# A change to a kernel

A Trainium2 kernel in Tile for eight cores. Each change is traced through the code before it is run; then its result is given, and at the end why.

## The inputs

From the reference program:

~~~python
D_MODEL = 2048
BATCH = 1
SEQ = 256
DEPTH = 1
MEM_LEN = 256
D_ATTN = D_MODEL // 2
D_POOL = D_MODEL - D_ATTN
DIFF_HEAD_DIM = 128
N_DIFF_HEADS = D_ATTN // (2 * DIFF_HEAD_DIM)
D_IN = 3 * D_ATTN + D_POOL
POOL_WINDOWS = (2, 4, 8, 16)
N_POOL_GROUPS = len(POOL_WINDOWS)
POOL_GROUP_DIM = D_POOL // N_POOL_GROUPS
N_XATTN_HEADS = 4
XATTN_HEAD_DIM = D_MODEL // N_XATTN_HEADS
D_FF = -(-8 * D_MODEL // (3 * 256)) * 256
Q_BLOCK = 128
EPS = 1e-6
NEG_INF = -1e30
kernel_name = "hymba_diffattn_pool_hybrid"
_drawn_inputs = setup_float32
def setup_float32(seed: int = 0) -> dict:
    key = jax.random.key(0)
    ks = jax.random.split(key, 24)
    def nrm(k, shape, s):
        return jax.random.normal(k, shape, jnp.float32) * s
    def gain(k, shape):
        return 1.0 + 0.02 * jax.random.normal(k, shape, jnp.float32)
    return {
        "x": nrm(ks[0], (BATCH, SEQ, D_MODEL), 1.0),
        "mem": nrm(ks[1], (BATCH, MEM_LEN, D_MODEL), 1.0),
        "norm_mix": gain(ks[2], (DEPTH, D_MODEL)),
        "w_in": nrm(ks[3], (DEPTH, D_MODEL, D_IN), D_MODEL ** -0.5),
        "lambda_q1": nrm(ks[4], (DEPTH, DIFF_HEAD_DIM), 0.1),
        "lambda_k1": nrm(ks[5], (DEPTH, DIFF_HEAD_DIM), 0.1),
        "lambda_q2": nrm(ks[6], (DEPTH, DIFF_HEAD_DIM), 0.1),
        "lambda_k2": nrm(ks[7], (DEPTH, DIFF_HEAD_DIM), 0.1),
        "subln": gain(ks[8], (DEPTH, 2 * DIFF_HEAD_DIM)),
        "pool_w": nrm(ks[9], (DEPTH, N_POOL_GROUPS, POOL_GROUP_DIM, POOL_GROUP_DIM), POOL_GROUP_DIM ** -0.5),
        "pool_scale": gain(ks[10], (DEPTH, D_POOL)),
        "w_o": nrm(ks[11], (DEPTH, D_MODEL, D_MODEL), D_MODEL ** -0.5),
        "norm_xattn": gain(ks[12], (DEPTH, D_MODEL)),
        "norm_mem": gain(ks[13], (DEPTH, D_MODEL)),
        "wq_x": nrm(ks[14], (DEPTH, D_MODEL, D_MODEL), D_MODEL ** -0.5),
        "wkv_x": nrm(ks[15], (DEPTH, D_MODEL, 2 * D_MODEL), D_MODEL ** -0.5),
        "wo_x": nrm(ks[16], (DEPTH, D_MODEL, D_MODEL), D_MODEL ** -0.5),
        "norm_ffn": gain(ks[17], (DEPTH, D_MODEL)),
        "w_gate": nrm(ks[18], (DEPTH, D_MODEL, D_FF), D_MODEL ** -0.5),
        "w_up": nrm(ks[19], (DEPTH, D_MODEL, D_FF), D_MODEL ** -0.5),
        "w_down": nrm(ks[20], (DEPTH, D_FF, D_MODEL), D_FF ** -0.5),
        "norm_final": gain(ks[21], (D_MODEL,)),
    }
def setup_float32(seed=0):
    import zlib
    import numpy as np
    out = dict(_drawn_inputs(seed))
    spreads = {}
    factors = {'norm_mix': 2.795,
     'lambda_q1': 7.738,
     'subln': 6.254,
     'pool_scale': 5.693,
     'norm_xattn': 8.0,
     'norm_mem': 8.0,
     'norm_ffn': 4.758,
     'norm_final': 2.764}
    for name, (base, spread) in spreads.items():
        noise = np.random.default_rng([zlib.crc32(name.encode()), seed]).standard_normal(out[name].shape)
        drawn = base * np.exp(spread * noise) if base else spread * noise
        out[name] = __import__('jax').numpy.asarray(drawn.astype(out[name].dtype))
    for name, factor in factors.items():
        out[name] = (out[name] * factor).astype(out[name].dtype)
    return out
def setup_inputs():
    return {k: jnp.asarray(v).astype(jnp.bfloat16) for k, v in setup_float32(0).items()}
~~~

## The kernel

This version passes the check below.

~~~python
import math
import numpy as np
import ml_dtypes
from concourse import mybir
import concourse.bass as bass
from concourse.libnrt import logical_to_physical_core_id
GROUP = [list(range(8))]
EPS = 1e-6
ALL = ("core_a", "core_b", "hbm")
AF = mybir.ActivationFunctionType
OP = mybir.AluOpType
AX = mybir.AxisListType
ET = mybir.EngineType
def input_shard_spec():
    return {
        "x": (None, None, ALL),
        "mem": (None, None, ALL),
        "norm_mix": (None, ALL),
        "norm_mem": (None, ALL),
        "norm_xattn": (None, ALL),
        "norm_ffn": (None, ALL),
        "norm_final": (ALL,),
        "wq_x": (None, None, ALL),
        "w_o": (None, None, ALL),
        "wo_x": (None, None, ALL),
        "w_gate": (None, None, ALL),
        "w_up": (None, None, ALL),
        "w_down": (None, None, ALL),
    }
def _consts():
    out = np.zeros((8, 128, 258), np.float32)
    outh = np.zeros((8, 128, 256), np.float32)
    a = np.arange(128)
    for r in range(8):
        h, j = r // 2, r % 2
        wl = (2, 4, 8, 16)[h]
        own = j * 128 + a
        for i in range(2):
            keys = i * 128 + a
            m = np.where(keys[None, :] <= own[:, None], 0.0, -1e30)
            out[r, :, i * 128:(i + 1) * 128] = m
            t = own[None, :]
            s = keys[:, None]
            cnt = np.minimum(t + 1, wl)
            A = np.where((s <= t) & (s > t - wl), 1.0 / cnt, 0.0) - (s == t)
            outh[r, :, i * 128:(i + 1) * 128] = A
        out[r, :, 256] = 1.0 - j
        out[r, :, 257] = j
    return out.astype(ml_dtypes.bfloat16), outh.astype(np.float16)
def kernel(tc, ins, outs):
    nc = tc.nc
    bf = mybir.dt.bfloat16
    f32 = mybir.dt.float32
    hf = mybir.dt.float16
    out = outs[0]
    KB = 1024
    cb, ch = _consts()
    cdram = nc.inline_tensor(cb, name="percore_consts")
    hdram = nc.inline_tensor(ch, name="percore_consts_h")
    pid = nc.partition_id()
    j = pid % 2
    jo = 1 - j
    h = pid // 2
    with tc.sbuf_pool(name="sb", bufs=1) as sb, tc.psum_pool(name="ps", bufs=4) as pp:
        cur = [108 * KB]
        def at(off, shape, dt, name):
            return sb.tile(shape, dt, name=name, tag=name, offset=off)
        def new(shape, dt, name):
            n = 4 if dt == f32 else 2
            for s in shape[1:]:
                n *= s
            n = (n + 31) // 32 * 32
            t = at(cur[0], shape, dt, name)
            cur[0] += n
            assert cur[0] <= 200 * KB, (name, cur[0])
            return t
        def bank(dt=f32, tag="bk"):
            return pp.tile([128, 512 if dt == f32 else 1024], dt, name="bank", tag=tag)
        def acc():
            return bank(f32, "acc")
        xs = at(0, [128, 2, 256], bf, "xs")
        ms = at(1 * KB, [128, 2, 256], bf, "ms")
        XTt = [at(8 * KB, [128, 8, 128], hf, "XT00"), at(10 * KB, [128, 8, 128], hf, "XT01"), at(12 * KB, [128, 8, 256], hf, "XT1")]
        XT = [[XTt[0][:], XTt[1][:]], [XTt[2][:, :, 0:128], XTt[2][:, :, 128:256]]]
        MT = [at((24 + 4 * z) * KB, [128, 8, 256], hf, f"MT{z}") for z in range(2)]
        wi = at(32 * KB, [128, 2, 2, 8, 256], bf, "wi")
        wk = at(48 * KB, [128, 2, 8, 256], bf, "wk")
        wv = at(56 * KB, [128, 2, 8, 256], bf, "wv")
        wo = at(76 * KB, [128, 16, 256], bf, "wo")
        wq = at(84 * KB, [128, 16, 256], bf, "wq")
        wox = at(92 * KB, [128, 16, 256], bf, "wox")
        Exs = new([128, 8, 4], bf, "Exs")
        Ems = new([128, 8, 4], bf, "Ems")
        E1p = new([128, 8, 256], hf, "E1p")
        E1a = new([128, 8, 256], hf, "E1a")
        E2a = new([128, 8, 256], hf, "E2a")
        E2b = new([128, 8, 256], hf, "E2b")
        E2s = new([128, 8, 4], bf, "E2s")
        E3 = [new([128, 8, 256], bf, f"E3{c}") for c in range(2)]
        E4a = new([128, 8, 256], bf, "E4a")
        E4b = new([128, 8, 256], bf, "E4b")
        E4s = new([128, 8, 4], bf, "E4s")
        E5 = [new([128, 8, 256], bf, f"E5{i}") for i in range(5)] + [new([64, 8, 256], bf, "E55")]
        E6 = [new([128, 8, w], bf, f"E6{c}") for c, w in enumerate((258, 130, 130))]
        ORA = new([128, 2, 512], hf, "ORA")
        ORB = new([128, 2, 512], hf, "ORB")
        Kr = new([128, 2, 256], hf, "Kr")
        PTr = new([128, 2, 128], hf, "PTr")
        qR = new([128, 2, 128], hf, "qR")
        cst = new([128, 258], bf, "cst")
        idt = new([128, 128], bf, "idt")
        csth = new([128, 256], hf, "csth")
        idh = new([128, 128], hf, "idh")
        mask = cst[:, 0:256]
        ident = idt[:]
        Apool = csth[:, 0:128], csth[:, 128:256]
        identh = idh[:]
        grow = new([8, 128], bf, "grow")
        gmx = new([128, 4], bf, "gmx")
        gT = new([128, 48], f32, "gT")
        gF = new([128, 256], bf, "gF")
        lamr = new([1, 4, 128], bf, "lamr")
        pw = new([128, 2, 256], bf, "pw")
        ones = new([128, 128], f32, "ones")
        onesb = new([128, 128], bf, "onesb")
        o2048 = new([128, 1], bf, "o2048")
        small = new([128, 96], f32, "small")
        sqa = new([128, 256], bf, "sqa")
        sqd = new([128, 256], bf, "sqd")
        diag = new([128, 2, 128], f32, "diag")
        rsB = new([128, 256], f32, "rsB")
        rsBm = new([128, 256], f32, "rsBm")
        x1 = new([128, 2, 256], f32, "x1")
        sq2 = new([128, 2, 256], bf, "sq2")
        sc = [0]
        def col(n=1):
            c = small[:, sc[0]:sc[0] + n]
            sc[0] += n
            return c
        SYNC = mybir.DependencyInfo(mybir.DependencyClass.Sync, mybir.DependencyReason.DATA)
        V, A, G, PE = nc.vector, nc.scalar, nc.gpsimd, nc.tensor
        recv = [*XTt, *MT, Exs, Ems, E1p, E1a, E2a, E2b, E2s, *E3, E4a, E4b, E4s, *E5, *E6, Kr, qR, PTr]
        x, mem = ins["x"], ins["mem"]
        wz = new([128, 256], bf, "wz")
        V.memset(wz[:], 0.0)
        V.memset(onesb[:], 1.0)
        G.affine_select(idt[:], onesb[:], [[1, 128]], OP.is_equal, 0.0, base=0, channel_multiplier=-1)
        with tc.collective(replica_groups=GROUP, shared_outs=[t[:] for t in recv] + [ORA[:, 1, :], ORB[:, 1, :]], sems=32) as cc, \
                tc.manual_schedule():
            S = list(cc.sems)
            si = [0]
            def bcast(dst, src, pat="R p f -> S p R f"):
                s = S[si[0]]
                si[0] += 1
                inc = cc.remote_dma_broadcast_einops(dst, src, remote_sem=s, repeat=pat)
                return lambda: cc.wait_inc(s, inc, acquire=[dst])
            def pairx(parts):
                ws = []
                for _ in parts:
                    ws.append(S[si[0]])
                    si[0] += 1
                for arm in tc.SwitchCoreId([ET.Pool], n=128):
                    ph = logical_to_physical_core_id(arm.logical ^ 1, arm.node_id_4)
                    for s, (dst, src) in zip(ws, parts):
                        cc.remote_dma(dst, src, remote_sem=s, pid=ph % 8, routing_id=arm.pa.rid, dma_engine_mask=0xffff)
                return [lambda s=s, dst=dst: cc.wait_inc(s, 16, acquire=[dst]) for s, (dst, src) in zip(ws, parts)]
            def ld(out_, in_, after=None, eng=nc.sync):
                i = eng.dma_start(out=out_, in_=in_)
                if after is not None:
                    tc.add_manual_dep(getattr(i, "ins", i), getattr(after, "ins", after).name, SYNC, reason="pace")
                return i
            ld2 = lambda o, i: ld(o, i, eng=nc.scalar)
            own = bass.ds(pid * 256, 256)
            ld(xs[:], x[0].rearrange("(t p) f -> p t f", p=128))
            ld2(gmx[:, 0:2], ins["norm_mix"][0].rearrange("(c p) -> p c", p=128))
            A.preload_act_table_set("natural_log_exp_and_others")
            ld2(gmx[:, 2:4], ins["norm_mem"][0].rearrange("(c p) -> p c", p=128))
            wiv = ins["w_in"][0].rearrange("(r z p) (s c) -> p r z s c", z=2, p=128, s=2)
            def ld_wi(z, s, q, after=None):
                ld(wi[:, z, s, 4 * q:4 * q + 4, :], wiv[:, 4 * q:4 * q + 4, z, s, bass.ds(j * 1024 + h * 256, 256)], after=after)
            ld_wi(0, 0, 0)
            ld_wi(0, 0, 1)
            wkvv = ins["wkv_x"][0].rearrange("(r z p) (s c) -> p r z s c", z=2, p=128, s=2)
            def ld_kv(s, z, q, after=None):
                ld((wk, wv)[s][:, z, 4 * q:4 * q + 4, :], wkvv[:, 4 * q:4 * q + 4, z, s, own], after=after)
            def warm(n):
                b = bank()
                for _ in range(n):
                    PE.matmul(b[:, 0:256], wz[:, 0:128], wz[:], start=True, stop=True)
            warm(4)
            V.memset(ones[:], 1.0)
            V.tensor_copy(idh[:], idt[:])
            V.memset(o2048[:], 1.0 / 2048.0)
            epsc, epsd, l08 = col(1), col(1), col(1)
            V.memset(epsc, EPS)
            V.memset(epsd, EPS / 256.0)
            V.memset(l08, math.log(0.8))
            f0 = col(2)
            def rsqrt(o_, i_, by16=False, bias=0.0):
                A.activation(o_, i_, AF.Ln, bias=epsd if by16 else epsc, scale=1.0 / 256.0 if by16 else 1.0)
                return A.activation(o_, o_, AF.Exp, scale=-0.5, bias=bias)
            def part_sq(src):
                p = col(2)
                A.activation(sqa[:], src[:, 0, :], AF.Square, scale=2048.0 ** -0.5, accum_out=p[:, 0:1])
                V.scalar_tensor_tensor(sqd[:], src[:, 1, :], 1.0 / 2048.0, src[:, 1, :], OP.mult, OP.mult, accum_out=p[:, 1:2])
                return p
            def send_sq(p, Es, hl):
                V.tensor_copy(hl[:, 0:2], p)
                V.tensor_tensor(hl[:, 2:4], p, hl[:, 0:2], OP.subtract)
                return bcast(Es[:], hl[:])
            def rstd(E, by16):
                ss, rs = col(2), col(2)
                V.reduce_sum(ss, E[:].rearrange("p r (l t) -> p t l r", l=2), AX.XY)
                rsqrt(rs, ss, by16)
                return rs
            def rowb(rs, c=1.0, out_=None):
                for t in range(2):
                    V.tensor_scalar(diag[:, t, :], ident, rs[:, t:t + 1], None, OP.mult)
                b = bank()
                for t in range(2):
                    PE.matmul(b[:, t * 128:(t + 1) * 128], ones[:], diag[:, t, :], start=True, stop=True)
                A.activation((out_ or rsB)[:], b[:, 0:256], AF.Copy, scale=c)
            def xpose(src, z):
                b = bank(bf)
                for t in range(2):
                    PE.transpose(b[:, t * 128:(t + 1) * 128], src[:, t, z * 128:(z + 1) * 128], ident)
                return b
            xsT = new([128, 2, 2, 128], hf, "xsT")
            hlx = new([128, 4], bf, "hlx")
            hlm = new([128, 4], bf, "hlm")
            msT = new([128, 2, 256], hf, "msT")
            V.tensor_scalar(gT[:, 0:2], gmx[:, 0:2], 1.0 / 16.0, None, OP.mult)
            wx = []
            px_ = part_sq(xs)
            for z in range(2):
                b = xpose(xs, z)
                V.tensor_scalar(xsT[:, z, 0, :], b[:, 0:128], gT[:, z:z + 1], None, OP.mult)
                gi = A.activation(xsT[:, z, 1, :], b[:, 128:256], AF.Copy, scale=gT[:, z:z + 1])
                if z == 0:
                    for t in range(2):
                        wx.append(bcast(XTt[t][:], xsT[:, 0, t, :]))
                else:
                    wx.append(bcast(XTt[2][:], xsT[:, 1, :, :].rearrange("p t f -> p (t f)")))
            wx.append(send_sq(px_, Exs, hlx))
            ld_wi(1, 0, 0, after=gi)
            ld_wi(1, 0, 1)
            ld(ms[:], mem[0].rearrange("(t p) f -> p t f", p=128))
            for z in range(2):
                for q in range(2):
                    ld_wi(z, 1, q)
            ld2(cst[:], cdram[bass.ds(pid, 1), :, :].rearrange("a p f -> p (a f)"))
            for i, n in enumerate(("lambda_q1", "lambda_k1", "lambda_q2", "lambda_k2")):
                ld(lamr[:, i, :], ins[n][0:1, :], eng=G)
            for n, r in (("subln", 4), ("norm_xattn", 0), ("norm_ffn", 2)):
                ld(grow[r:r + 2, :], ins[n][0].rearrange("(a b) -> a b", b=128), eng=G)
            ld(grow[6:8, :], ins["pool_scale"][0, bass.ds(h * 256, 256)].rearrange("(a b) -> a b", b=128), eng=G)
            warm(6)
            bqk = [acc(), acc()]
            bvu = [acc(), acc()]
            def sp2(ap):
                return ap.rearrange("p (t f) -> p t f", f=128)
            def mm_qk(z, r0, r1, ts, ms_=(0, 1)):
                for t in ts:
                    for m in ms_:
                        for r in range(r0, r1):
                            PE.matmul(bqk[m][:, t * 128:(t + 1) * 128], wi[:, z, 0, r, m * 128:(m + 1) * 128], XT[z][t][:, r, :],
                                      start=z == 0 and r == 0 and t == 0, stop=z == 1 and r == 7 and t == 1)
            def mm_vu(z, r0, r1):
                for t in range(2):
                    for r in range(r0, r1):
                        PE.matmul(bvu[t][:, 0:256], XT[z][t][:, r, :], wi[:, z, 1, r, :], start=z == 0 and r == 0, stop=z == 1 and r == 7)
            for w in wx:
                w()
            mm_qk(0, 0, 8, (0,))
            mm_qk(0, 0, 8, (1,))
            warm(3)
            mm_qk(1, 0, 4, (0, 1))
            rsx = rstd(Exs, True)
            rowb(rsx, 128.0 ** -0.25)
            for m in range(2):
                mm_qk(1, 4, 8, (0, 1), (m,))
                gi = V.tensor_tensor(ORA[:, 0, m * 256:(m + 1) * 256], bqk[m][:, 0:256], rsB[:], OP.mult)
                if m == 0:
                    gi0 = gi
            (w_a,) = pairx([(ORA[:, 1, :], ORA[:, 0, :])])
            ld(csth[:], hdram[bass.ds(pid, 1), :, :].rearrange("a p f -> p (a f)"), after=gi0)
            ld(pw[:], ins["pool_w"][0, bass.ds(h, 1), :, :].rearrange("a (t p) f -> p (a t) f", p=128))
            mm_vu(0, 0, 4)
            w_ms = send_sq(part_sq(ms), Ems, hlm)
            V.tensor_scalar(gT[:, 16:18], gmx[:, 2:4], 1.0 / 16.0, None, OP.mult)
            bmt = [xpose(ms, z) for z in range(2)]
            A.activation(msT[:, 0, :], bmt[0][:, 0:256], AF.Copy, scale=gT[:, 16:17])
            w_m0 = bcast(MT[0][:], msT[:, 0, :])
            lt = at(104 * KB + 512, [1, 2, 128], f32, "lt")
            lv = lamr[:].rearrange("p (a b) f -> p a b f", b=2)
            V.tensor_tensor(lt[:], lv[:, :, 0, :], lv[:, :, 1, :], OP.mult)
            ls, le, nlam = col(2), col(2), col(1)
            V.reduce_sum(ls[0:1, :], lt[:], AX.X)
            mm_vu(0, 4, 8)
            bs = [bank(), bank()]
            P = at(100 * KB, [128, 2, 256], hf, "P")
            mx, sm, rc = col(2), col(2), col(2)
            oraf = ORA[:].rearrange("p a f -> p (a f)")
            orbf = ORB[:].rearrange("p a f -> p (a f)")
            for m in range(2):
                PE.matmul(bs[m][:, 0:256], ident, mask, start=True, stop=False)
            w_a()
            w_ms()
            for m in range(2):
                PE.matmul(bs[m][:, 0:256], oraf[:, bass.ds(j * 640 + m * 256, 128)], oraf[:, bass.ds(jo * 512 + m * 256, 256)], start=False, stop=True)
            wg0 = at(101 * KB + 512, [128, 256], hf, "wg0")
            wgt = at(102 * KB, [128, 256], hf, "wgt")
            po = at(101 * KB, [128, 2, 128], hf, "po")
            for m in range(2):
                V.reduce_max(mx[:, m:m + 1], bs[m][:, 0:256], AX.X, negate=True)
                A.activation(P[:, m, :], bs[m][:, 0:256], AF.Exp, bias=mx[:, m:m + 1], scale=1.0, accum_out=sm[:, m:m + 1])
            V.tensor_scalar(msT[:, 1, :], bmt[1][:, 0:256], gT[:, 17:18], None, OP.mult)
            rsm = rstd(Ems, True)
            mm_vu(1, 0, 4)
            bl = bank()
            PE.matmul(bl[:, 0:2], ones[0:1, :], ls[0:1, :], start=True, stop=True)
            A.activation(le, bl[:, 0:2], AF.Exp)
            mm_vu(1, 4, 8)
            for t in range(2):
                V.tensor_scalar(diag[:, t, :], ident, rsm[:, t:t + 1], None, OP.mult)
            go = [A.activation(ORB[:, 0, t * 256:(t + 1) * 256], bvu[t][:, 0:256], AF.Copy, scale=rsx[:, t:t + 1]) for t in range(2)]
            V.tensor_copy(f0, cst[:, 256:258])
            V.reciprocal(rc[:, 0:1], sm[:, 0:1])
            V.tensor_scalar(wg0[:], P[:, 0, :], rc[:, 0:1], None, OP.mult)
            V.scalar_tensor_tensor(nlam, le[:, 1:2], -0.2, le[:, 0:1], OP.add, OP.subtract)
            V.reciprocal(rc[:, 1:2], sm[:, 1:2])
            V.tensor_tensor(rc[:, 1:2], rc[:, 1:2], nlam, OP.mult)
            V.scalar_tensor_tensor(wgt[:], P[:, 1, :], rc[:, 1:2], wg0[:], OP.mult, OP.add)
            (w_b,) = pairx([(ORB[:, 1, :], ORB[:, 0, :])])
            wov = ins["w_o"][0].rearrange("(k p) c -> p k c", p=128)
            def ld_wo(q, n, after=None):
                ld(wo[:, 4 * q:4 * q + 4 * n, :], wov[:, 4 * q:4 * q + 4 * n, :], after=after)
            wqv = ins["wq_x"][0].rearrange("(r z p) c -> p r z c", p=128, z=2)
            wqt = wq[:].rearrange("p (r z) c -> p r z c", z=2)
            def ld_wq(z, r0, r1, after=None):
                ld(wqt[:, r0:r1, z, :], wqv[:, r0:r1, z, :], after=after)
            ld_wo(2, 2, after=gi0)
            ld_wo(0, 1)
            ld_wo(1, 1, after=go[0])
            ld_kv(0, 0, 0)
            ld_kv(0, 0, 1)
            kvb = [acc() for _ in range(4)]
            def proj_k(z, r0, r1):
                for t in range(2):
                    for r in range(r0, r1):
                        PE.matmul(kvb[t][:, 0:256], wk[:, z, r, t * 128:(t + 1) * 128], MT[z][:, r, :], start=z == 0 and r == 0, stop=z == 1 and r == 7)
            def proj_v(z, r0, r1):
                for r in range(r0, r1):
                    for t in range(2):
                        PE.matmul(kvb[2 + t][:, 0:256], MT[z][:, r, t * 128:(t + 1) * 128], wv[:, z, r, :], start=z == 0 and r == 0, stop=z == 1 and r == 7)
            brm = bank()
            for t in range(2):
                PE.matmul(brm[:, t * 128:(t + 1) * 128], ones[:], diag[:, t, :], start=True, stop=True)
            A.copy(rsBm[:], brm[:, 0:256])
            wT = at(102 * KB + 512, [128, 2, 128], hf, "wT")
            bt = bank(hf)
            for t in range(2):
                PE.transpose(bt[:, t * 128:(t + 1) * 128], wgt[:, t * 128:(t + 1) * 128], identh)
            V.tensor_copy(wT[:], sp2(bt[:, 0:256]))
            gp = bank(bf)
            PE.transpose(gp[:, 0:8], grow[:], ident[0:8, 0:8])
            V.tensor_copy(gT[:, 34:40], gp[:, 2:8])
            V.tensor_scalar(gT[:, 32:34], gp[:, 0:2], 1.0 / 16.0, None, OP.mult)
            w_b()
            bp = [bank(), bank()]
            for c in range(2):
                for t in range(2):
                    PE.matmul(bp[c][:, 0:128], orbf[:, bass.ds(jo * 512 + t * 256 + c * 128, 128)], Apool[t], start=t == 0, stop=t == 1)
                (V.tensor_copy, A.copy)[c](po[:, c, :], bp[c][:, 0:128])
            bo = bank()
            for d in range(2):
                for t in range(2):
                    PE.matmul(bo[:, d * 128:(d + 1) * 128], orbf[:, bass.ds(j * 512 + t * 256 + d * 128, 128)], wT[:, t, :], start=t == 0, stop=t == 1)
            sqo = at(103 * KB, [128, 2, 128], bf, "sqo")
            A.activation(sqo[:], sp2(bo[:, 0:256]), AF.Square, scale=1.0 / 16.0)
            bm = [bank(), bank()]
            M1 = new([128, 2, 256], hf, "M1")
            for d in range(2):
                for c in range(2):
                    PE.matmul(bm[d][:, 0:128], pw[:, c, d * 128:(d + 1) * 128], po[:, c, :], start=c == 0, stop=c == 1)
                gi = V.tensor_scalar(M1[:, 0, d * 128:(d + 1) * 128], bm[d][:, 0:128], gT[:, 38 + d:39 + d], None, OP.mult)
            w1p = bcast(E1p[:], M1[:, 0, :])
            og = at(KB * 104 + 512, [128, 2, 128], f32, "og")
            rsO = at(103 * KB + 512, [128, 128], f32, "rsO")
            for d in range(2):
                V.tensor_scalar(og[:, d, :], bo[:, d * 128:(d + 1) * 128], gT[:, 36 + d:37 + d], None, OP.mult)
            warm(4)
            bss = bank()
            for d in range(2):
                PE.matmul(bss[:, 0:128], onesb[:], sqo[:, d, :], start=d == 0, stop=d == 1)
            rsqrt(rsO[:], bss[:, 0:128], bias=l08)
            gi = V.tensor_tensor(sp2(M1[:, 1, :]), og[:], rsO[:].unsqueeze(1).to_broadcast([128, 2, 128]), OP.mult)
            w1a = bcast(E1a[:], M1[:, 1, :])
            ld_wq(0, 0, 8, after=gi)
            ld_wq(1, 0, 8)
            w_m0()
            proj_k(0, 0, 4)
            M2 = new([128, 2, 256], hf, "M2")
            hl2 = new([128, 4], bf, "hl2")
            E1pv = E1p[:].rearrange("p r (s f) -> p (r s) f", s=2)
            E1av = E1a[:].rearrange("p r (s f) -> p (r s) f", s=2)
            def ssqs(sq_, hl, Es):
                bq2 = bank()
                for t in range(2):
                    for c in range(2):
                        PE.matmul(bq2[:, t:t + 1], sq_[:, c, t * 128:(t + 1) * 128], o2048[:], start=c == 0, stop=c == 1)
                V.tensor_copy(hl[:, 0:2], bq2[:, 0:2])
                gi = V.tensor_tensor(hl[:, 2:4], bq2[:, 0:2], hl[:, 0:2], OP.subtract)
                return bcast(Es[:], hl[:]), gi
            x1g = at(80 * KB, [128, 2, 256], f32, "x1g")
            bb = [bank(), bank()]
            w1p()
            w1a()
            for ct in range(2):
                cs = slice(ct * 128, (ct + 1) * 128)
                for t in range(2):
                    PE.matmul(bb[ct][:, t * 128:(t + 1) * 128], xs[:, t, cs], ident, start=t == 0, stop=False)
                for hh in range(4):
                    for d in range(2):
                        PE.matmul(bb[ct][:, 0:256], wo[:, 8 + 2 * hh + d, cs], E1pv[:, 4 * hh + d:4 * hh + d + 3:2, :], start=False, stop=False)
            ws = []
            for ct in range(2):
                cs = slice(ct * 128, (ct + 1) * 128)
                for hh in range(4):
                    for d in range(2):
                        PE.matmul(bb[ct][:, 0:256], wo[:, 2 * hh + d, cs], E1av[:, 4 * hh + d:4 * hh + d + 3:2, :], start=False, stop=hh == 3 and d == 1)
                gM = V.tensor_scalar(M2[:, ct, :], bb[ct][:, 0:256], gT[:, 32 + ct:33 + ct], None, OP.mult)
                A.activation(sq2[:, ct, :], bb[ct][:, 0:256], AF.Square)
                ws.append(bcast((E2a, E2b)[ct][:], M2[:, ct, :]))
            w, gi = ssqs(sq2, hl2, E2s)
            ws.append(w)
            proj_k(0, 4, 8)
            w_m1 = bcast(MT[1][:], msT[:, 1, :])
            for ct in range(2):
                A.copy(x1[:, ct, :], bb[ct][:, 0:256])
                V.tensor_scalar(x1g[:, ct, :], x1[:, ct, :], gT[:, 34 + ct:35 + ct], None, OP.mult)
            for w in ws:
                w()
            w_m1()
            for z in range(2):
                ld_kv(0, 1, z, after=gM)
            woxv = ins["wo_x"][0].rearrange("(r z p) c -> p r z c", p=128, z=2)
            woxt = wox[:].rearrange("p (r z) c -> p r z c", z=2)
            def ld_wox(q, after=None):
                ld(woxt[:, :, q, :], woxv[:, :, q, :], after=after)
            qL = at(16 * KB, [128, 2, 128], hf, "qL")
            qS = at(17 * KB, [128, 2, 128], hf, "qS")
            qb = [bank() for _ in range(2)]
            for c, E in enumerate((E2a, E2b)):
                for r in range(8):
                    for d in range(2):
                        PE.matmul(qb[d][:, 0:256], wq[:, 2 * r + c, d * 128:(d + 1) * 128], E[:, r, 0:256],
                                  start=c == 0 and r == 0, stop=c == 1 and r == 7)
            for d in range(2):
                gi = V.tensor_copy(qS[:, d, :], qb[d][:, bass.ds(jo * 128, 128)])
                A.copy(qL[:, d, :], qb[d][:, bass.ds(j * 128, 128)])
            (w_q,) = pairx([(qR[:], qS[:])])
            rs2 = rstd(E2s, True)
            scl, scl2 = col(1), col(1)
            V.tensor_scalar(scl, rs2[:, 0:1], f0[:, 0:1], 512.0 ** -0.5, OP.mult, OP.mult)
            V.tensor_scalar(scl2, rs2[:, 1:2], f0[:, 1:2], 512.0 ** -0.5, OP.mult, OP.mult)
            V.tensor_tensor(scl, scl, scl2, OP.add)
            ld_kv(1, 0, 0, after=gi)
            ld_kv(1, 0, 1)
            proj_k(1, 0, 4)
            proj_k(1, 4, 8)
            Ko = new([128, 2, 256], hf, "Ko")
            for t in range(2):
                gi = V.tensor_tensor(Ko[:, t, :], kvb[t][:, 0:256], rsBm[:], OP.mult)
                if t == 0:
                    ld_kv(1, 1, 0, after=gi)
                    ld_kv(1, 1, 1)
                    ld_wox(0)
                    ld_wox(1)
            (w_k,) = pairx([(Kr[:], Ko[:])])
            proj_v(0, 0, 5)
            w_k()
            w_q()
            gu = [at(32 * KB, [128, 2, 16, 256], bf, "gu0"), at(48 * KB, [128, 2, 16, 448], bf, "gu1")]
            gv = ins["w_gate"][0].rearrange("(r z p) c -> p r z c", p=128, z=2)
            uv = ins["w_up"][0].rearrange("(r z p) c -> p r z c", p=128, z=2)
            def ld_gu(i, k, up, r0, r1, after=None):
                c0, c1 = ((0, 256), (256, 704))[i]
                ld(gu[i][:, up, :, :].rearrange("p (r z) c -> p r z c", z=2)[:, r0:r1, k, :], (uv if up else gv)[:, r0:r1, k, c0:c1], after=after)
            bS = bank()
            for d in range(4):
                kk = Ko[:, d, :] if d < 2 else Kr[:, d - 2, :]
                qq = qL[:, d, :] if d < 2 else qR[:, d - 2, :]
                PE.matmul(bS[:, 0:256], qq, kk, start=d == 0, stop=d == 3)
            mx2, sm2 = col(1), col(1)
            V.reduce_max(mx2, bS[:, 0:256], AX.X)
            V.tensor_scalar(mx2, mx2, scl, -1.0, OP.mult, OP.mult)
            px = at(18 * KB, [128, 256], hf, "px")
            pn = at(18 * KB + 512, [128, 256], hf, "pn")
            A.activation(px[:], bS[:, 0:256], AF.Exp, bias=mx2, scale=scl, accum_out=sm2)
            V.reciprocal(sm2, sm2)
            V.tensor_scalar(pn[:], px[:], sm2, None, OP.mult)
            proj_v(0, 5, 8)
            proj_v(1, 0, 5)
            bt3 = bank(hf)
            for t in range(2):
                PE.transpose(bt3[:, t * 128:(t + 1) * 128], pn[:, t * 128:(t + 1) * 128], identh)
            pT = at(19 * KB, [128, 2, 128], hf, "pT")
            gi = V.tensor_copy(pT[:], sp2(bt3[:, 0:256]))
            (w_p,) = pairx([(PTr[:], pT[:])])
            ld_gu(0, 0, 0, 0, 8, after=gi)
            proj_v(1, 5, 8)
            Vo = new([128, 2, 256], hf, "Vo")
            A.activation(Vo[:, 0, :], kvb[2][:, 0:256], AF.Copy, scale=rsm[:, 0:1])
            V.tensor_scalar(Vo[:, 1, :], kvb[3][:, 0:256], rsm[:, 1:2], None, OP.mult)
            M3 = at(20 * KB, [128, 2, 2, 128], bf, "M3")
            b3 = [bank(), bank()]
            for s, pt in ((0, pT), (1, PTr)):
                if s == 1:
                    w_p()
                for c in range(2):
                    for t in range(2):
                        PE.matmul(b3[c][:, s * 128:(s + 1) * 128], Vo[:, t, c * 128:(c + 1) * 128], pt[:, t, :], start=s == 0 and t == 0, stop=s == 1 and t == 1)
            ws = []
            V.tensor_copy(M3[:, 0, 0, :], b3[0][:, 0:128])
            A.copy(M3[:, 1, 0, :], b3[1][:, 0:128])
            V.tensor_copy(M3[:, 0, 1, :], b3[0][:, 128:256])
            gi = A.copy(M3[:, 1, 1, :], b3[1][:, 128:256])
            for c in range(2):
                ws.append(bcast(E3[c][:], M3[:, c, :, :].rearrange("p a f -> p (a f)")))
            for w in ws:
                w()
            ld_gu(0, 1, 0, 0, 8, after=gi)
            ld_gu(0, 0, 1, 0, 4)
            x2 = at(84 * KB, [128, 2, 256], f32, "x2")
            x2b = at(86 * KB, [128, 2, 256], bf, "x2b")
            M4 = at(87 * KB, [128, 2, 256], bf, "M4")
            hl4 = new([128, 4], bf, "hl4")
            warm(18)
            b4 = [bank(), bank()]
            for c, ct, r0, r1 in ((0, 0, 0, 8), (0, 1, 0, 4), (1, 0, 0, 8), (0, 1, 4, 8), (1, 1, 0, 8)):
                for r in range(r0, r1):
                    w, E = wox[:, 2 * r + c, ct * 128:(ct + 1) * 128], E3[c]
                    st, sp = c == 0 and r == 0, c == 1 and r == 7
                    if r % 2 == 0:
                        PE.matmul(b4[ct][:, 0:256], w, E[:, r, :], start=st, stop=sp)
                    else:
                        PE.matmul(b4[ct][:, 0:128], w, E[:, r, 128:256], start=st, stop=False)
                        PE.matmul(b4[ct][:, 128:256], w, E[:, r, 0:128], start=False, stop=sp)
            ws = []
            for ct in range(2):
                gi = V.scalar_tensor_tensor(M4[:, ct, :], b4[ct][:, 0:256], gT[:, 34 + ct:35 + ct], x1g[:, ct, :], OP.mult, OP.add)
                ws.append(bcast((E4a, E4b)[ct][:], M4[:, ct, :]))
            for ct in range(2):
                V.tensor_tensor(x2[:, ct, :], b4[ct][:, 0:256], x1[:, ct, :], OP.add)
                A.activation(sq2[:, ct, :], x2[:, ct, :], AF.Square)
            warm(10)
            w, gs_ = ssqs(sq2, hl4, E4s)
            ws.append(w)
            for ct in range(2):
                A.copy(x2b[:, ct, :], x2[:, ct, :])
            parts = [(0, 0, 256), (1, 0, 128), (1, 128, 256)]
            by = [bank() for _ in parts]
            for n, (t, c0, c1) in enumerate(parts):
                for ct in range(c0 // 128, c1 // 128):
                    PE.matmul(by[n][:, ct * 128 - c0:(ct + 1) * 128 - c0], x2b[:, ct, t * 128:(t + 1) * 128], ident, start=ct * 128 == c0, stop=False)
            for w in ws:
                w()
            ld_gu(0, 0, 1, 4, 8, after=gi)
            ld_gu(0, 1, 1, 0, 4)
            ld_gu(0, 1, 1, 4, 8, after=gs_)
            for up in range(2):
                for k in range(2):
                    for q in range(2):
                        ld_gu(1, k, up, 4 * q, 4 * q + 4)
            wd = at(0, [128, 5, 8, 256], bf, "wd")
            wdl = at(20 * KB, [64, 8, 256], bf, "wdl")
            wdv = ins["w_down"][0].rearrange("(R f) c -> R f c", f=704)
            for i in range(5):
                ld(wd[:, i, :, :], wdv[:, i * 128:(i + 1) * 128, :].rearrange("R p c -> p R c"))
            ld(wdl[:], wdv[:, 640:704, :].rearrange("R p c -> p R c"))
            ld(gF[:], ins["norm_final"][:].unsqueeze(0).to_broadcast([128, 256]))
            E4 = (E4a, E4b)
            gs = at(24 * KB, [128, 2, 256], f32, "gs")
            us = at(26 * KB, [128, 2, 256], f32, "us")
            sg = at(28 * KB, [128, 2, 256], f32, "sg")
            hid = at(88 * KB, [128, 6, 256], bf, "hid")
            def hidden(i, bg, bu, n=128):
                z = i % 2
                V.tensor_tensor(gs[0:n, z, :], bg, rsB[0:n, :], OP.mult)
                A.activation(sg[0:n, z, :], gs[0:n, z, :], AF.Silu)
                V.tensor_tensor(us[0:n, z, :], bu, rsB[128 - n:128, :], OP.mult)
                V.tensor_tensor(hid[0:n, i, :], us[0:n, z, :], sg[0:n, z, :], OP.mult)
                bcast(E5[i][:], hid[0:n, i, :])()
            def prj(b, ws_, c):
                for r in range(8):
                    PE.matmul(b[:, 0:256], ws_(2 * r + c), E4[c][:, r, 0:256], start=c == 0 and r == 0, stop=c == 1 and r == 7)
            def wsel(q, up, c0):
                return lambda k: (gu[0] if q == 0 else gu[1])[:, up, k, c0:c0 + 128]
            for q in range(2):
                bg, bu = [acc(), acc()], [acc(), acc()]
                for c in range(2):
                    for z in range(2):
                        prj(bg[z], wsel(q, 0, z * 128), c)
                if q == 0:
                    rs4 = rstd(E4s, False)
                    rowb(rs4)
                    A.preload_act_table_set("silu_and_others")
                for z in range(2):
                    for c in range(2):
                        prj(bu[z], wsel(q, 1, z * 128), c)
                    hidden(2 * q + z, bg[z][:, 0:256], bu[z][:, 0:256])
            gc = at(100 * KB, [128, 16, 128], bf, "gc")
            for up in range(2):
                V.tensor_copy(gc[:, :, up * 64:(up + 1) * 64], gu[1][:, up, :, 384:448])
            bg, bu, bl2 = acc(), acc(), acc()
            for b, w in ((bg, wsel(2, 0, 256)), (bu, wsel(2, 1, 256))):
                for c in range(2):
                    prj(b, w, c)
            hidden(4, bg[:, 0:256], bu[:, 0:256])
            for c in range(2):
                prj(bl2, lambda k: gc[:, k, :], c)
            hidden(5, bl2[0:64, 0:256], bl2[64:128, 0:256], 64)
            A.preload_act_table_set("natural_log_exp_and_others")
            def down(n, i):
                t, c0, c1 = parts[n]
                for r in range(8):
                    w = wd[:, i, r, c0:c1] if i < 5 else wdl[:, r, c0:c1]
                    PE.matmul(by[n][:, 0:c1 - c0], E5[i][:, r, t * 128:(t + 1) * 128], w, start=False, stop=i == 5 and r == 7)
            for i in range(4):
                for n in range(3):
                    down(n, i)
            M6 = [at(82 * KB + 544 * n, [128, c1 - c0 + 2], bf, f"M6{n}") for n, (t, c0, c1) in enumerate(parts)]
            yo = at(92 * KB, [128, 2, 8, 256], bf, "yo")
            p6 = col(4)
            V.memset(M6[2][:, 129:130], 0.0)
            ws = []
            for n, (t, c0, c1) in enumerate(parts):
                down(n, 4)
                down(n, 5)
                w = c1 - c0
                V.tensor_tensor(M6[n][:, 0:w], by[n][:, 0:w], gF[:, c0:c1], OP.mult)
                tot = p6[:, n:n + 1]
                A.activation(sqa[:, 0:w], by[n][:, 0:w], AF.Square, scale=2048.0 ** -0.5, accum_out=tot)
                V.tensor_copy(M6[n][:, w:w + 1], tot)
                if n < 2:
                    V.tensor_tensor(M6[n][:, w + 1:w + 2], tot, M6[n][:, w:w + 1], OP.subtract)
                ws.append(bcast(E6[n][:], M6[n][:]))
            ssy = col(3)
            ws[0]()
            V.reduce_sum(ssy[:, 0:1], E6[0][:, :, 256:258], AX.XY)
            rsqrt(ssy[:, 0:1], ssy[:, 0:1])
            for hh in range(2):
                rs_ = slice(4 * hh, 4 * hh + 4)
                V.tensor_scalar(yo[:, 0, rs_, :], E6[0][:, rs_, 0:256], ssy[:, 0:1], None, OP.mult)
            ws[1]()
            V.reduce_sum(ssy[:, 1:2], E6[1][:, :, 128:130], AX.XY)
            V.tensor_scalar(ssy[:, 1:2], ssy[:, 1:2], EPS, None, OP.add)
            ws[2]()
            V.reduce_sum(ssy[:, 2:3], E6[2][:, :, 128:129], AX.XY)
            A.activation(ssy[:, 2:3], ssy[:, 2:3], AF.Ln, bias=ssy[:, 1:2])
            A.activation(ssy[:, 2:3], ssy[:, 2:3], AF.Exp, scale=-0.5)
            for p, r0, r1 in ((0, 0, 3), (1, 0, 3), (0, 3, 5), (1, 3, 8)):
                V.tensor_scalar(yo[:, 1, r0:r1, 128 * p:128 * p + 128], E6[1 + p][:, r0:r1, 0:128], ssy[:, 2:3], None, OP.mult)
            A.activation(yo[:, 1, 5:8, 0:128], E6[1][:, 5:8, 0:128], AF.Copy, scale=ssy[:, 2:3])
        for t, r0, r1, eng in ((0, 0, 4, nc.sync), (0, 4, 8, nc.sync), (1, 0, 3, nc.sync), (1, 3, 8, nc.scalar)):
            eng.dma_start(out=out[0, t * 128:(t + 1) * 128, r0 * 256:r1 * 256], in_=yo[:, t, r0:r1, :].rearrange("p r f -> p (r f)"))
~~~

## The check

Each version is built for the chip and then run in the instruction-level simulator with its race detector on. The run must end, and the outputs must be finite and agree with the reference within bounds. A version can fail by a data race, a semaphore race, a deadlock, NaN or inf, wrong values, a read of memory that it has not written, or a refusal by the build. The simulator fills memory that was never written with NaN and refuses most reads of bytes that still belong to an earlier tile. Tile gives a tile its slot at its first write; tiles of one tag take their slots in the order in which the code first writes them, while other ready work may be reordered; a deadlock over slots is found when the kernel is built.

## Change 1, to the kernel above

~~~diff
--- before.py
+++ after.py
@@ -320,6 +320,10 @@
             bl = bank()
             PE.matmul(bl[:, 0:2], ones[0:1, :], ls[0:1, :], start=True, stop=True)
             A.activation(le, bl[:, 0:2], AF.Exp)
+            gp = bank(bf)
+            PE.transpose(gp[:, 0:8], grow[:], ident[0:8, 0:8])
+            V.tensor_copy(gT[:, 34:40], gp[:, 2:8])
+            V.tensor_scalar(gT[:, 32:34], gp[:, 0:2], 1.0 / 16.0, None, OP.mult)
             mm_vu(1, 4, 8)
             for t in range(2):
                 V.tensor_scalar(diag[:, t, :], ident, rsm[:, t:t + 1], None, OP.mult)
@@ -362,10 +366,6 @@
             for t in range(2):
                 PE.transpose(bt[:, t * 128:(t + 1) * 128], wgt[:, t * 128:(t + 1) * 128], identh)
             V.tensor_copy(wT[:], sp2(bt[:, 0:256]))
-            gp = bank(bf)
-            PE.transpose(gp[:, 0:8], grow[:], ident[0:8, 0:8])
-            V.tensor_copy(gT[:, 34:40], gp[:, 2:8])
-            V.tensor_scalar(gT[:, 32:34], gp[:, 0:2], 1.0 / 16.0, None, OP.mult)
             w_b()
             bp = [bank(), bank()]
             for c in range(2):
@@ -383,7 +383,10 @@
             for d in range(2):
                 for c in range(2):
                     PE.matmul(bm[d][:, 0:128], pw[:, c, d * 128:(d + 1) * 128], po[:, c, :], start=c == 0, stop=c == 1)
-                gi = V.tensor_scalar(M1[:, 0, d * 128:(d + 1) * 128], bm[d][:, 0:128], gT[:, 38 + d:39 + d], None, OP.mult)
+                if d == 0:
+                    V.tensor_scalar(M1[:, 0, 0:128], bm[0][:, 0:128], gT[:, 38:39], None, OP.mult)
+                else:
+                    A.activation(M1[:, 0, 128:256], bm[1][:, 0:128], AF.Copy, scale=gT[:, 39:40])
             w1p = bcast(E1p[:], M1[:, 0, :])
             og = at(KB * 104 + 512, [128, 2, 128], f32, "og")
             rsO = at(103 * KB + 512, [128, 128], f32, "rsO")
@@ -397,7 +400,7 @@
             gi = V.tensor_tensor(sp2(M1[:, 1, :]), og[:], rsO[:].unsqueeze(1).to_broadcast([128, 2, 128]), OP.mult)
             w1a = bcast(E1a[:], M1[:, 1, :])
             ld_wq(0, 0, 8, after=gi)
-            ld_wq(1, 0, 8)
+            ld_wq(1, 0, 4)
             w_m0()
             proj_k(0, 0, 4)
             M2 = new([128, 2, 256], hf, "M2")
@@ -416,25 +419,30 @@
             bb = [bank(), bank()]
             w1p()
             w1a()
+            def p2(ct, att, hs):
+                E, k0 = (E1av, 0) if att else (E1pv, 8)
+                for hh in hs:
+                    for d in range(2):
+                        PE.matmul(bb[ct][:, 0:256], wo[:, k0 + 2 * hh + d, ct * 128:(ct + 1) * 128], E[:, 4 * hh + d:4 * hh + d + 3:2, :],
+                                  start=False, stop=att == 1 and hh == 3 and d == 1)
             for ct in range(2):
-                cs = slice(ct * 128, (ct + 1) * 128)
-                for t in range(2):
-                    PE.matmul(bb[ct][:, t * 128:(t + 1) * 128], xs[:, t, cs], ident, start=t == 0, stop=False)
-                for hh in range(4):
-                    for d in range(2):
-                        PE.matmul(bb[ct][:, 0:256], wo[:, 8 + 2 * hh + d, cs], E1pv[:, 4 * hh + d:4 * hh + d + 3:2, :], start=False, stop=False)
+                for t in range(2):
+                    PE.matmul(bb[ct][:, t * 128:(t + 1) * 128], xs[:, t, ct * 128:(ct + 1) * 128], ident, start=t == 0, stop=False)
+            p2(0, 0, range(4))
+            p2(1, 0, range(2))
             ws = []
             for ct in range(2):
-                cs = slice(ct * 128, (ct + 1) * 128)
-                for hh in range(4):
-                    for d in range(2):
-                        PE.matmul(bb[ct][:, 0:256], wo[:, 2 * hh + d, cs], E1av[:, 4 * hh + d:4 * hh + d + 3:2, :], start=False, stop=hh == 3 and d == 1)
-                gM = V.tensor_scalar(M2[:, ct, :], bb[ct][:, 0:256], gT[:, 32 + ct:33 + ct], None, OP.mult)
+                if ct == 1:
+                    p2(1, 0, range(2, 4))
+                p2(ct, 1, range(4))
+                gM_ = V.tensor_scalar(M2[:, ct, :], bb[ct][:, 0:256], gT[:, 32 + ct:33 + ct], None, OP.mult)
+                if ct == 0:
+                    gM = gM_
                 A.activation(sq2[:, ct, :], bb[ct][:, 0:256], AF.Square)
                 ws.append(bcast((E2a, E2b)[ct][:], M2[:, ct, :]))
+            proj_k(0, 4, 8)
             w, gi = ssqs(sq2, hl2, E2s)
             ws.append(w)
-            proj_k(0, 4, 8)
             w_m1 = bcast(MT[1][:], msT[:, 1, :])
             for ct in range(2):
                 A.copy(x1[:, ct, :], bb[ct][:, 0:256])
@@ -442,8 +450,12 @@
             for w in ws:
                 w()
             w_m1()
+            ld_wq(1, 4, 8, after=gM)
+            for q in range(2):
+                ld_kv(0, 1, q)
             for z in range(2):
-                ld_kv(0, 1, z, after=gM)
+                for q in range(2):
+                    ld_kv(1, z, q)
             woxv = ins["wo_x"][0].rearrange("(r z p) c -> p r z c", p=128, z=2)
             woxt = wox[:].rearrange("p (r z) c -> p r z c", z=2)
             def ld_wox(q, after=None):
@@ -465,17 +477,14 @@
             V.tensor_scalar(scl, rs2[:, 0:1], f0[:, 0:1], 512.0 ** -0.5, OP.mult, OP.mult)
             V.tensor_scalar(scl2, rs2[:, 1:2], f0[:, 1:2], 512.0 ** -0.5, OP.mult, OP.mult)
             V.tensor_tensor(scl, scl, scl2, OP.add)
-            ld_kv(1, 0, 0, after=gi)
-            ld_kv(1, 0, 1)
+            gq = gi
             proj_k(1, 0, 4)
             proj_k(1, 4, 8)
             Ko = new([128, 2, 256], hf, "Ko")
             for t in range(2):
                 gi = V.tensor_tensor(Ko[:, t, :], kvb[t][:, 0:256], rsBm[:], OP.mult)
                 if t == 0:
-                    ld_kv(1, 1, 0, after=gi)
-                    ld_kv(1, 1, 1)
-                    ld_wox(0)
+                    ld_wox(0, after=gi)
                     ld_wox(1)
             (w_k,) = pairx([(Kr[:], Ko[:])])
             proj_v(0, 0, 5)
@@ -514,18 +523,18 @@
             A.activation(Vo[:, 0, :], kvb[2][:, 0:256], AF.Copy, scale=rsm[:, 0:1])
             V.tensor_scalar(Vo[:, 1, :], kvb[3][:, 0:256], rsm[:, 1:2], None, OP.mult)
             M3 = at(20 * KB, [128, 2, 2, 128], bf, "M3")
-            b3 = [bank(), bank()]
+            b3 = [[bank(), bank()] for _ in range(2)]
+            ws = []
             for s, pt in ((0, pT), (1, PTr)):
                 if s == 1:
                     w_p()
                 for c in range(2):
                     for t in range(2):
-                        PE.matmul(b3[c][:, s * 128:(s + 1) * 128], Vo[:, t, c * 128:(c + 1) * 128], pt[:, t, :], start=s == 0 and t == 0, stop=s == 1 and t == 1)
-            ws = []
-            V.tensor_copy(M3[:, 0, 0, :], b3[0][:, 0:128])
-            A.copy(M3[:, 1, 0, :], b3[1][:, 0:128])
-            V.tensor_copy(M3[:, 0, 1, :], b3[0][:, 128:256])
-            gi = A.copy(M3[:, 1, 1, :], b3[1][:, 128:256])
+                        PE.matmul(b3[s][c][:, 0:128], Vo[:, t, c * 128:(c + 1) * 128], pt[:, t, :], start=t == 0, stop=t == 1)
+                    if c == 0:
+                        V.tensor_copy(M3[:, c, s, :], b3[s][c][:, 0:128])
+                    else:
+                        gi = A.copy(M3[:, c, s, :], b3[s][c][:, 0:128])
             for c in range(2):
                 ws.append(bcast(E3[c][:], M3[:, c, :, :].rearrange("p a f -> p (a f)")))
             for w in ws:
@@ -554,32 +563,10 @@
             for ct in range(2):
                 V.tensor_tensor(x2[:, ct, :], b4[ct][:, 0:256], x1[:, ct, :], OP.add)
                 A.activation(sq2[:, ct, :], x2[:, ct, :], AF.Square)
-            warm(10)
-            w, gs_ = ssqs(sq2, hl4, E4s)
-            ws.append(w)
-            for ct in range(2):
-                A.copy(x2b[:, ct, :], x2[:, ct, :])
-            parts = [(0, 0, 256), (1, 0, 128), (1, 128, 256)]
-            by = [bank() for _ in parts]
-            for n, (t, c0, c1) in enumerate(parts):
-                for ct in range(c0 // 128, c1 // 128):
-                    PE.matmul(by[n][:, ct * 128 - c0:(ct + 1) * 128 - c0], x2b[:, ct, t * 128:(t + 1) * 128], ident, start=ct * 128 == c0, stop=False)
             for w in ws:
                 w()
             ld_gu(0, 0, 1, 4, 8, after=gi)
             ld_gu(0, 1, 1, 0, 4)
-            ld_gu(0, 1, 1, 4, 8, after=gs_)
-            for up in range(2):
-                for k in range(2):
-                    for q in range(2):
-                        ld_gu(1, k, up, 4 * q, 4 * q + 4)
-            wd = at(0, [128, 5, 8, 256], bf, "wd")
-            wdl = at(20 * KB, [64, 8, 256], bf, "wdl")
-            wdv = ins["w_down"][0].rearrange("(R f) c -> R f c", f=704)
-            for i in range(5):
-                ld(wd[:, i, :, :], wdv[:, i * 128:(i + 1) * 128, :].rearrange("R p c -> p R c"))
-            ld(wdl[:], wdv[:, 640:704, :].rearrange("R p c -> p R c"))
-            ld(gF[:], ins["norm_final"][:].unsqueeze(0).to_broadcast([128, 256]))
             E4 = (E4a, E4b)
             gs = at(24 * KB, [128, 2, 256], f32, "gs")
             us = at(26 * KB, [128, 2, 256], f32, "us")
@@ -599,9 +586,36 @@
                 return lambda k: (gu[0] if q == 0 else gu[1])[:, up, k, c0:c0 + 128]
             for q in range(2):
                 bg, bu = [acc(), acc()], [acc(), acc()]
-                for c in range(2):
+                if q == 0:
+                    prj(bg[0], wsel(q, 0, 0), 0)
+                    w, gs_ = ssqs(sq2, hl4, E4s)
+                    for ct in range(2):
+                        A.copy(x2b[:, ct, :], x2[:, ct, :])
+                    w()
+                    ld_gu(0, 1, 1, 4, 8, after=gs_)
+                    for up in range(2):
+                        for k in range(2):
+                            for q in range(2):
+                                ld_gu(1, k, up, 4 * q, 4 * q + 4)
+                    wd = at(0, [128, 5, 8, 256], bf, "wd")
+                    wdl = at(20 * KB, [64, 8, 256], bf, "wdl")
+                    wdv = ins["w_down"][0].rearrange("(R f) c -> R f c", f=704)
+                    for i in range(5):
+                        ld(wd[:, i, :, :], wdv[:, i * 128:(i + 1) * 128, :].rearrange("R p c -> p R c"))
+                    ld(wdl[:], wdv[:, 640:704, :].rearrange("R p c -> p R c"))
+                    ld(gF[:], ins["norm_final"][:].unsqueeze(0).to_broadcast([128, 256]))
+                    prj(bg[1], wsel(q, 0, 128), 0)
+                    parts = [(0, 0, 256), (1, 0, 128), (1, 128, 256)]
+                    by = [bank() for _ in parts]
+                    for n, (t, c0, c1) in enumerate(parts):
+                        for ct in range(c0 // 128, c1 // 128):
+                            PE.matmul(by[n][:, ct * 128 - c0:(ct + 1) * 128 - c0], x2b[:, ct, t * 128:(t + 1) * 128], ident, start=ct * 128 == c0, stop=False)
                     for z in range(2):
-                        prj(bg[z], wsel(q, 0, z * 128), c)
+                        prj(bg[z], wsel(q, 0, z * 128), 1)
+                else:
+                    for c in range(2):
+                        for z in range(2):
+                            prj(bg[z], wsel(q, 0, z * 128), c)
                 if q == 0:
                     rs4 = rstd(E4s, False)
                     rowb(rs4)
@@ -627,17 +641,14 @@
                 for r in range(8):
                     w = wd[:, i, r, c0:c1] if i < 5 else wdl[:, r, c0:c1]
                     PE.matmul(by[n][:, 0:c1 - c0], E5[i][:, r, t * 128:(t + 1) * 128], w, start=False, stop=i == 5 and r == 7)
-            for i in range(4):
-                for n in range(3):
-                    down(n, i)
+            for n, i in ((0, 0), (0, 1), (1, 0), (2, 0), (1, 1), (2, 1), (0, 2), (0, 3)):
+                down(n, i)
             M6 = [at(82 * KB + 544 * n, [128, c1 - c0 + 2], bf, f"M6{n}") for n, (t, c0, c1) in enumerate(parts)]
             yo = at(92 * KB, [128, 2, 8, 256], bf, "yo")
             p6 = col(4)
             V.memset(M6[2][:, 129:130], 0.0)
-            ws = []
-            for n, (t, c0, c1) in enumerate(parts):
-                down(n, 4)
-                down(n, 5)
+            def send_y(n):
+                t, c0, c1 = parts[n]
                 w = c1 - c0
                 V.tensor_tensor(M6[n][:, 0:w], by[n][:, 0:w], gF[:, c0:c1], OP.mult)
                 tot = p6[:, n:n + 1]
@@ -645,18 +656,27 @@
                 V.tensor_copy(M6[n][:, w:w + 1], tot)
                 if n < 2:
                     V.tensor_tensor(M6[n][:, w + 1:w + 2], tot, M6[n][:, w:w + 1], OP.subtract)
-                ws.append(bcast(E6[n][:], M6[n][:]))
+                return bcast(E6[n][:], M6[n][:])
             ssy = col(3)
-            ws[0]()
+            down(0, 4)
+            down(0, 5)
+            w_y = send_y(0)
+            w_y()
             V.reduce_sum(ssy[:, 0:1], E6[0][:, :, 256:258], AX.XY)
             rsqrt(ssy[:, 0:1], ssy[:, 0:1])
             for hh in range(2):
                 rs_ = slice(4 * hh, 4 * hh + 4)
                 V.tensor_scalar(yo[:, 0, rs_, :], E6[0][:, rs_, 0:256], ssy[:, 0:1], None, OP.mult)
-            ws[1]()
+            for n, i in ((1, 2), (2, 2), (1, 3), (2, 3), (1, 4), (1, 5)):
+                down(n, i)
+            w_y1 = send_y(1)
+            down(2, 4)
+            down(2, 5)
+            w_y2 = send_y(2)
+            w_y1()
             V.reduce_sum(ssy[:, 1:2], E6[1][:, :, 128:130], AX.XY)
             V.tensor_scalar(ssy[:, 1:2], ssy[:, 1:2], EPS, None, OP.add)
-            ws[2]()
+            w_y2()
             V.reduce_sum(ssy[:, 2:3], E6[2][:, :, 128:129], AX.XY)
             A.activation(ssy[:, 2:3], ssy[:, 2:3], AF.Ln, bias=ssy[:, 1:2])
             A.activation(ssy[:, 2:3], ssy[:, 2:3], AF.Exp, scale=-0.5)
~~~

### Trace

1. The hunks in order.
   - `gp` (tag "bk"), its transpose and the `gT[:, 32:40]` writes move ahead of `mm_vu(1, 4, 8)`.
   - The second half of `M1[:, 0]` moves to ScalarE.
   - `ld_wq(1, 0, 8)` is split in two, the second half after `gM`.
   - `p2` reorders the accumulation into `bb`, and `gM` becomes the ct 0 instruction.
   - `proj_k(0, 4, 8)` goes before `ssqs`.
   - `ld_kv(1, z, q)` moves up, and `ld_wox(0)` takes a dependency.
   - `b3` becomes four banks.
   - `ssqs(sq2, hl4, E4s)`, the `x2b` copies, `ld_gu(1, ...)`, `wd`, `wdl`, `gF`, `parts` and `by` move inside the `for q in range(2)` gate/up loop.
   - The `down` order changes, with `send_y` replacing the tail loop.

2. `gp` earlier. Does a "bk" slot exist? Tag "bk" has 4 slots. The first writes run bmt[0], bmt[1], bs[0], bs[1], with the `rowb` and warm banks earlier and already finished. `bl` takes bmt[0]'s slot, released by the `msT[:, 0, :]` copy. `gp` can take bmt[1]'s, released by the `msT[:, 1, :]` VectorE op, which stands above `rstd(Ems, True)`. `grow` is filled by the gpsimd loads earlier in the text. The next user, `brm`, can take bs[0]'s or any other free slot; the exp of bs[0] precedes it. The columns of `gT` it writes (32 to 39) are first read at `M1`, later. No fault here.

3. `M1` on ScalarE. `A.activation(M1[:, 0, 128:256], bm[1][:, 0:128], AF.Copy, scale=gT[:, 39:40])` reads PSUM and writes SBUF fp16, which ScalarE may do. Columns 38 and 39 hold `gp[:, 6:8]`, the pool scale. The variable `gi` is assigned again at the `M1[:, 1, :]` product before `ld_wq(0, 0, 8, after=gi)` uses it. Closed.

4. `p2` and the loads. For ct 0: identity t=0 with start, t=1, then E1p hh 0..3 on `wo` rows 8..15, then E1a hh 0..3 on rows 0..7, with stop at hh 3, d 1. For ct 1: identity, E1p hh 0, 1, then hh 2, 3 and E1a. Each product occurs once, and the two `bb` groups sit in different banks, so neither start flag clears the other's bits. `x1g` at 80 KB lies over `wo` rows 8..11, whose last reads come earlier in the text, and Tile tracks that overlap. `ld_wq(1, 4, 8, after=gM)` completes r 4..7 of z=1 before the `qb` products in the text. `ld_kv(0, 1, q)` and `ld_kv(1, z, q)` cover wk z=1 and both z of wv in halves 0..3 and 4..7. All are issued before their readers.

5. `b3`. Four banks b3[0][0], b3[0][1], b3[1][0], b3[1][1] take four "bk" slots. The earlier holders `bS` and `bt3` are read by ops above, and so are the `qb` banks. Every b3 group is t=0 start, t=1 stop, in its own bank. All four quarters of `M3` are written before the `E3` broadcasts read them. No deadlock follows from slots.

6. The gate/up loop. The outer header is `for q in range(2):`. Does the moved block keep q? First trip: q = 0, `prj(bg[0], wsel(q, 0, 0), 0)` reads gu[0], c0 = 0. Then come `ssqs`, the copies, `w()`, `ld_gu(0, 1, 1, 4, 8, after=gs_)`, and then
   `for up in range(2): for k in range(2): for q in range(2): ld_gu(1, k, up, 4 * q, 4 * q + 4)`.
   This inner loop is in the same function body and binds the same name q. After its last trip (up = 1, k = 1, q = 1), q is 1. The earlier place of this loop lay before the outer `for`, which rebinds q, so there it was harmless.

7. The rest of the first outer trip with q = 1. `prj(bg[1], wsel(q, 0, 128), 0)` now selects gu[1], and so do both `prj(bg[z], wsel(q, 0, z * 128), 1)`. bg[0] thus mixes gu[0] for c = 0 with gu[1] for c = 1. The memory read is loaded, as the eight `ld_gu(1, ...)` stand above; the result is finite but wrong.
   The following `if q == 0:` is false. So `rs4 = rstd(E4s, False)`, `rowb(rs4)` and the silu preload are skipped. The second outer trip has q = 1 as well, so they are skipped there too. `rsB` keeps the values of `rowb(rsx, 128.0 ** -0.25)`: written, but of another norm.

8. The hidden tiles of the first trip. `hidden(2 * q + z, ...)` gives i = 2 for z = 0 and i = 3 for z = 1. It writes `hid[:, 2]` and `hid[:, 3]` and broadcasts to E5[2] and E5[3]. Second outer trip: q = 1, the else branch, and `hidden` again with i = 2 and 3. After the loop come i = 4 and i = 5. So the six calls give 2, 3, 2, 3, 4, 5. Six semaphores are still taken, as for 0..5, so the pool of 32 is not exceeded on this account.

9. Does the double send into E5[2] fail earlier as a race? The second write of `hid[:, 2, :]` must follow the first broadcast's read of it, and the first arrival is acquired by `bcast(...)()` before the second is issued in the text. Each trip takes its own semaphore from `S`, so no wait is shared between the two. No unordered pair is shown by these lines.

10. Who writes E5[0] and E5[1]? The only writer of any E5 tile is `bcast(E5[i][:], hid[0:n, i, :])()` inside `hidden`, and i never equals 0 or 1. The other calls of `bcast` go to XTt, MT, E1 to E4, Exs, Ems, E6. E5[0] is allocated by `new` at its own offset, so nothing else places bytes there either. Its reader is the first `down`: `for n, i in ((0, 0), (0, 1), (1, 0), ...)`, which does `PE.matmul(by[0][:, 0:256], E5[0][:, r, 0:128], wd[:, 0, r, 0:256], start=False, ...)`. This reads 128 partitions of memory that was never written. The operand is NaN-filled in the simulator, so the NaN would also spread into `by[0]`, but the read itself comes first.

11. Remaining places. `by` takes three "bk" slots; `ssqs` frees its bank by reading it into `hl4`. `wd` at 0 to 20 KB and `wdl` at 20 KB stand over earlier tiles whose readers are above. The new `down` order gives each n the i values 0..5 once: n=0: 0,1,2,3,4,5; n=1: 0,1,2,3,4,5; n=2: 0,1,2,3,4,5, with stop at i = 5. `send_y` is called once for each n. These close.

12. Weighing. The rebinding of q in step 6 is certain on every schedule and every core. It causes wrong gate sums and a stale `rsB`, both finite, and it leaves E5[0] and E5[1] unwritten. A finite mismatch would be seen only at the final comparison, while the unwritten read is met at `down(0, 0)`. The forecast is a read of never-written memory; the lesser alternatives are its appearance as NaN or as a refusal by the build.

Verdict before the run: it reads memory that it has not written, or goes out of bounds (chance of passing: 2 in 100).

### Result

The version read memory that it had not written, or went out of bounds.

~~~text
concourse.bass_interp.WorkerFailure: Worker process crashed during simulation: 1 (exit code 1), 2 (exit code 1), 3 (exit code 1), 4 (exit code 1), 5 (exit code 1), 6 (exit code 1), 7 (exit code 1), 8 (exit code 1)
Worker 1 raised RuntimeError: Attempt to read data for sbuf tensor E50_132 (id: 31) accessed memory that's uninitialized
(The other workers' errors are in this exception's `raised`, and on stderr.)
~~~

## Trying a fix

Step 6 found it: the moved load loop rebinds `q`. The tile `E50` in the message, shown as `E50_132` (id 31), is E5[0], left unwritten as step 10 says; worker 1's text is shown, and all eight failed. The inner loop needs its own name.

~~~diff
--- before.py
+++ after.py
@@ -596,6 +596,6 @@
                     for up in range(2):
                         for k in range(2):
-                            for q in range(2):
-                                ld_gu(1, k, up, 4 * q, 4 * q + 4)
+                            for rh in range(2):
+                                ld_gu(1, k, up, 4 * rh, 4 * rh + 4)
                     wd = at(0, [128, 5, 8, 256], bf, "wd")
                     wdl = at(20 * KB, [64, 8, 256], bf, "wdl")
~~~

With q kept at 0, the first trip reads gu[0], runs `rowb(rs4)` and the silu preload, and `hidden` is called with 0 to 5 once each, so E5[0] and E5[1] are sent. The bank count holds: three for `by` and one for `rowb`. Six sends still take six semaphores. The remaining risk is a fault behind the crash, in the new `down` and `send_y` order, which recounts cleanly. Chance of passing: 90 in 100.

The patched version passed the check.

The pass confirms that renaming the one inner loop variable is enough: the check, which compares the outputs, no longer meets unwritten memory or any other failure. The patch cures the fault, adds no ordering and gives up no part of the change or any overlap; the printed code shows no second place to mend. The other hunks were run only together, and the patched version was not run on a chip.

## Why change 1 failed

The rule is Python's: a `for` rebinds the name in the enclosing function and does not restore it. An outer `for` sets its name again only at the start of its next trip, so every line between the inner loop and that point sees the inner loop's last value.

A chip would be harmed too: the program built is wrong, with stale bytes for E5[0] and E5[1], mixed gate weights and the wrong `rsB` (not run).

The trace in hindsight. Steps 6, 8 and 10 decided it.

Step 9's reason does not carry its conclusion: "the first arrival is acquired by `bcast(...)()` before the second is issued". `cc.wait_inc` here only declares that the semaphore will gain a count and itself holds no engine; this core's later reads and writes of E5[2], the buffer in `acquire=[dst]`, wait for it, and `hid` is not named there. That wait therefore orders neither the rewrite of `hid[:, 2, :]` nor a peer's second push into E5[2] behind the landing of its first push on this core, so the doubt over the two pushes stays open for the failing version. The patched version does not have it, since each i from 0 to 5 is sent once.

The wrong gate sums and stale `rsB` of step 7 share the cause and are absent from the patched version too. The pass settles the slot and load-order doubts of steps 2 to 5 and 11 for the simulator.

To carry over. When a block with its own loops is moved inside another Python loop, compare every name that the block binds, its loop variables first, with the enclosing loop variable and the other names that later lines still read, and run the enclosing index by hand through the lines after the moved block, including the tile indices built from it.
